# A change to a kernel

A Trainium2 kernel in raw Bass. Each change is traced through the code before it is run; then its result is given, and at the end why.

## The inputs

From the reference program:

~~~python
D_MODEL = 1024
BATCH = 1
SEQ = 256
DEPTH = 2
HEAD_DIM = 128
N_MEM_TOK = 256
MEM_HEADS = 4
MEM_W = MEM_HEADS * HEAD_DIM
A_GROUPS = ((128, 1), (512, 4), (2048, 16))
N_A_GROUPS = len(A_GROUPS)
A_HEADS = 8
A_W = A_HEADS * HEAD_DIM
B_Q_HEADS = 8
B_KV_HEADS = 2
B_GROUP = B_Q_HEADS // B_KV_HEADS
B_W = B_Q_HEADS * HEAD_DIM
B_KV_W = B_KV_HEADS * HEAD_DIM
MIX_W = A_W
BRANCH_W = MIX_W + MEM_W
IN_A = 3 * N_A_GROUPS * A_W + MEM_W + BRANCH_W
IN_B = B_W + 2 * B_KV_W + MEM_W + BRANCH_W
ROPE_THETA = 500000.0
ROT_DIM_A = HEAD_DIM // 4
AXIAL_THETA = 10000.0
GRID_W = 64
Q_BLOCK = 128
EPS = 1e-6
N_A = (DEPTH + 1) // 2
N_B = DEPTH // 2
HEAD_DIM_2 = 64
ROPE_THETA_2 = 10000.0
A_KV_HEADS = 2
A_WINDOW = 128
B_HEADS = 4
IDX_HEADS = 4
IDX_DIM = 64
IDX_TOPK_MAX = 256
IDX_W_SCALE = (IDX_HEADS * IDX_DIM) ** -0.5
C_HEADS = 4
C_NOPE = 64
C_ROPE = 32
C_V = 64
C_Q_RANK = 256
C_KV_RANK = 128
A_Q = A_HEADS * HEAD_DIM_2
A_KV = A_KV_HEADS * HEAD_DIM_2
B_KV = HEAD_DIM_2
def setup_inputs(seed=0):
    out = dict(first_inputs(seed))
    for name, value in second_inputs(seed + 1).items():
        if name != "x":
            out[name + "_2"] = value
    return out
def setup_inputs(seed=0):
    import zlib
    import numpy as np
    out = dict(_drawn_inputs(seed))
    spreads = {}
    factors = {'norm_g': 3.528,
     'mem_norm_g': 8.0,
     'mem_qn_g': 8.0,
     'mem_kn_g': 7.062,
     'qn_a': 8.0,
     'kn_a': 8.0,
     'qn_b': 8.0,
     'kn_b': 8.0,
     'attn_sinks_2': 22.945,
     'c_q_norm_g_2': 8.0,
     'c_kv_norm_g_2': 8.0}
    for name, (base, spread) in spreads.items():
        noise = np.random.default_rng([zlib.crc32(name.encode()), seed]).standard_normal(out[name].shape)
        drawn = base * np.exp(spread * noise) if base else spread * noise
        out[name] = __import__('jax').numpy.asarray(drawn.astype(out[name].dtype))
    for name, factor in factors.items():
        out[name] = (out[name] * factor).astype(out[name].dtype)
    return out
~~~

## The kernel

This version passes the check below. Parts that the changes do not touch are left out, as marked.

~~~python
TOK, D, P = 256, 1024, 128
BIG = 1e30
MARK = -3e38
def constants():
    import numpy as np
    f = np.float32
    parts, cols, at = ([], []), {}, [0, 0]
    def put(name, a, n=0):
        a = np.ascontiguousarray(a, dtype=f).reshape(P, -1)
        cols[name] = (at[n], at[n] + a.shape[1])
        at[n] += a.shape[1]
        parts[n].append(a)
# ... lines 13 to 44 left out
def program(nc, t, out, cols, keep):
# ... lines 46 to 50 left out
    AX = mybir.AxisListType.X
    MUL, ADD, SUB, MAX = ALU.mult, ALU.add, ALU.subtract, ALU.max
    ctx = ExitStack()
    with ctx:
# ... lines 55 to 66 left out
        def sem(name):
            return ctx.enter_context(nc.semaphore(name))
        class Queue:
            def __init__(self, name, engine):
                self.name, self.engine, self.sem, self.n, self.seen = name, engine, sem("s_" + name), 0, {}
            def wait(self, deps):
                for d in deps:
                    if d is None:
                        continue
                    s, v = d
                    if self.seen.get(id(s), 0) < v:
                        self.seen[id(s)] = v
                        self.engine.wait_ge(s, v)
            def now(self):
                return (self.sem, self.n)
            def op(self, fn, *deps):
                self.wait(deps)
                self.n += 1
                fn(self.engine).then_inc(self.sem, 1)
                return self.now()
            def quiet(self, fn, *deps):
                self.wait(deps)
                fn(self.engine)
            def chain(self, fn, *deps):
                return self.op(fn, self.now() if self.n else None, *deps)
            def enter(self, s):
                self.outside = (self.sem, self.n, dict(self.seen))
                self.sem, self.n = s, 0
            def leave(self):
                self.sem, self.n, self.seen = self.outside
        PE, DV, AC = Queue("pe", nc.tensor), Queue("dv", nc.vector), Queue("ac", nc.scalar)
        PO, SP = Queue("po", nc.gpsimd), Queue("sp", nc.sync)
        V = DV.chain
        class Loads:
            def __init__(self, name, queue=None):
                self.sem, self.n, self.queue = sem(name), 0, queue or SP
            def load(self, dst, src, *deps):
                self.queue.wait(deps)
                self.n += 16
                self.queue.engine.dma_start(dst, src).then_inc(self.sem, 16)
                return (self.sem, self.n)
# ... lines 108 to 119 left out
        def mm(o, lhsT, rhs, start, stop, *deps, last=False):
            fn = lambda e: e.matmul(o, lhsT, rhs, start=start, stop=stop)
            if last:
                return PE.op(fn, *deps)
            PE.quiet(fn, *deps)
        def tr(o, i, ident, *deps, last=False):
            fn = lambda e: e.transpose(o, i, ident)
            if last:
                return PE.op(fn, *deps)
            PE.quiet(fn, *deps)
# ... lines 130 to 138 left out
        X = sb("X", P, 2, D)
# ... lines 140 to 143 left out
        qT = sb("qT", P, 4, TOK)
        kT = sb("kT", P, 4, TOK)
        S = sb("S", P, 2, 4, TOK)
        PT = sb("PT", P, 2, 2, 4, P)
        Y = sb("Y", P, 2, 1536)
        G = sb("G", P, 2, 1536)
# ... lines 150 to 152 left out
        H2 = arena[:, :].rearrange("p (t c) -> p t c", t=2)
# ... lines 154 to 169 left out
        grow = sb("grow", 32, P, at=("qT", 0))
        NS = 3
        ring = [sb(f"ring{i}", P, 2048) for i in range(NS)] + [sb("ring_G", P, 2048, at=("G", 4096)), sb("ring_K", P, 2048, at=("mKT", 0))]
        NR = len(ring)
        ring_loads = [Loads(f"d_ring{i}") for i in range(NR)]
        ring_free, ring_last, ring_full = [None] * NR, [-1] * NR, [False] * NR
        ring_n = [0]
        def fetch(view, srcs, n_places):
# ... lines 178 to 182 left out
            for src in srcs:
                n = src.shape[2]
                tok = ring_loads[i].load(dst[:, :, at_:at_ + n], src, ring_free[i])
# ... lines 186 to 200 left out
        def rows_slab(w, k0):
            v = w[k0 * P:(k0 + 4) * P, :].rearrange("(k p) n -> p k n", p=P)
            return [(lambda r: r[:, :].rearrange("p (k n) -> p k n", k=2), [v[:, 2 * h:2 * h + 2, :]]) for h in range(2)]
        def rows_half(w):
            return [(lambda r: r[:, :].rearrange("p (k n) -> p k n", k=2), [w.rearrange("(k p) n -> p k n", p=P)])]
        plan = []
        OUT_ORDER, OUT_ORDER_1 = [0, 2, 1], [2, 0, 1]
        GATES_AFTER = {1: [0], 5: [2, 1]}
        UN = [(hb, g) for hb in range(2) for g in range(3)]
        wa = t["w_in_a"][0]
        plan += [("mk0", cols_slab(t["w_mem_kv"][0], 0, 512)), ("mv0", cols_slab(t["w_mem_kv"][0], 512, 1024))]
        for u, (hb, g) in enumerate(UN):
            for n in range(3):
                c = n * 3072 + g * 1024 + hb * 512
                plan.append((f"a{hb}{g}{n}", cols_slab(wa, c, c + 512)))
                if u == 5 and n == 0:
                    plan.append(("mq0", cols_slab(wa, 9216, 9728)))
            for n in GATES_AFTER.get(u, []):
                plan.append((f"g0{n}", cols_slab(wa, 9728 + 512 * n, 10240 + 512 * n)))
        plan += [(f"o0{n}", rows_slab(t["w_out"][0], 4 * n)) for n in OUT_ORDER]
        wb = t["w_in_b"][0]
        plan += [("mk1", cols_slab(t["w_mem_kv"][1], 0, 512)), ("mv1", cols_slab(t["w_mem_kv"][1], 512, 1024))]
        plan += [("mq1", cols_slab(wb, 1536, 2048)), ("bkv", cols_slab(wb, 1024, 1536)), ("bq0", cols_slab(wb, 0, 512)),
                 ("bq1", cols_slab(wb, 512, 1024))]
        plan += [(f"g1{n}", cols_slab(wb, 2048 + 512 * n, 2560 + 512 * n)) for n in OUT_ORDER_1]
        plan += [(f"o1{n}", rows_slab(t["w_out"][1], 4 * n)) for n in OUT_ORDER_1]
        SPLITS = [(1024, 1476), (1476, 1892), (512, 1024), (0, 512)]
# ... lines 228 to 234 stand in the diff
                    plan.append((f"dn{l}{e - 1}", rows_half(t["w_down_2"][l, e - 1])))
            plan.append((f"dn{l}15", rows_half(t["w_down_2"][l, 15])))
        plan = [((name, h), half) for name, halves in plan for h, half in enumerate(halves)]
        started = {}
        at = [0]
        cut_quarters, taken = [], [0]
        def half_slab(n):
            key, (view, srcs) = plan[n]
            if key not in started:
                started[key] = fetch(view, srcs, NR if key[0][:2] in ("gu", "dn") else NS)
            return started[key]
        def cut_to(n):
            while len(cut_quarters) < min(n, 2 * len(plan)):
                q = len(cut_quarters)
                h = half_slab(q // 2)
                i = parts_n[0] % NQ
                parts_n[0] += 1
                k = h["t"].shape[1] // 2
                src = h["t"][:, (q % 2) * k:(q % 2 + 1) * k, :]
                w = src.shape[2]
                dst = [x[:, 0:k * w].rearrange("p (k n) -> p k n", k=k) for x in parts[i]]
                tok = split(src, dst, h["tok"], parts_free[i])
                if q % 2:
                    ring_free[h["i"]], ring_full[h["i"]] = tok, False
                cut_quarters.append((dst, tok, i))
        order = {key: n for n, (key, _) in enumerate(plan)}
        def quarter(name, h, q):
            n = 2 * order[name, h] + q
            assert n == taken[0]
            taken[0] += 1
            cut_to(n + NQ - 1)
            return cut_quarters[n]
        def ahead(name):
            n = order[name, 0]
            cut_to(2 * n + NQ - 1)
            for h in range(n, n + (NQ - 1) // 2 + NR):
                half_slab(h)
        def done_with(i, tok):
            parts_free[i] = tok
        def mm3(o, a, b, start, stop, *deps, last=False):
            for n, (x, y) in enumerate(((0, 0), (0, 1), (1, 0))):
# ... lines 276 to 281 stand in the diff
            return [d_mem[i].load(M0[:, i, :], t["mem"][0, i * P:(i + 1) * P, :], *deps) for i in range(2)]
        d_id.load(const[:, 0:keep], t["const"][:, 0:keep])
        d_id.load(grow[0:16, :], t["norm_g"].rearrange("l (k p) -> (l k) p", p=P))
        k_id = d_id.load(grow[16:32, :], t["mem_norm_g"].rearrange("l (k p) -> (l k) p", p=P))
        k_mem = load_mem()
        k_x = d_x.load(X[:, :, :], t["x"][0].rearrange("(t p) d -> p t d", p=P))
        k_const = d_const.load(const[:, keep:t["const"].shape[1]], t["const"][:, keep:])
        for h in range(NS):
            half_slab(h)
        row_at = {}
        r_at = [0]
        def row(names, ap, n):
            for m, name in enumerate(names):
                row_at[name] = (r_at[0] + m * n, r_at[0] + (m + 1) * n)
            a = r_at[0]
            r_at[0] += len(names) * n
            return d_rows.load(rows[:, a:r_at[0]], ap.rearrange("l n -> (l n)").unsqueeze(0).to_broadcast([P, len(names) * n]))
        row(["qa0", "qa1", "qa2"], t["qn_a"][0], P)
        row(["ka0", "ka1", "ka2"], t["kn_a"][0], P)
        row(["qb"], t["qn_b"], P)
        row(["kb"], t["kn_b"], P)
        row(["mq0", "mq1"], t["mem_qn_g"], P)
        row(["mk0", "mk1"], t["mem_kn_g"], P)
        k_rows = row(["rb"], t["router_bias_2"].unsqueeze(0), 16)
        def late_rows(dep):
            AC.wait([dep])
# ... lines 308 to 324 left out
        def rstd(ss, n, scale, eps, dep, meanwhile=None):
            v, y, a, r = small(n), small(n), small(n), small(n)
            ln = AC.op(lambda e: e.activation(y, ss, ACT.Ln, bias=K(eps), scale=scale), dep, k_id, DV.now())
# ... lines 328 to 347 left out
        def flip(src, n, dst, dep, gain=None, each=False):
            pair, toks = isinstance(dst, list), []
            for j0 in range(0, n, 2):
                b = att_bank()
                k = min(2, n - j0)
                for j in range(j0, j0 + k):
                    for i in range(2):
                        o = b.t[:, (j - j0) * TOK + i * P:(j - j0) * TOK + (i + 1) * P]
                        tok = tr(o, src(i, j), ident, dep, b.free, k_id, last=(j == j0 + k - 1 and i == 1))
                if gain is None:
                    o = b.t[:, 0:k * TOK].rearrange("p (j n) -> p j n", j=k)
                    if pair:
                        b.free = split(o, [d[:, j0:j0 + k, :] for d in dst], tok)
                    else:
                        b.free = AC.op(lambda e: e.activation(dst[:, j0:j0 + k, :], o, ACT.Copy), tok)
                else:
                    for j in range(j0, j0 + k):
                        o = b.t[:, (j - j0) * TOK:(j - j0 + 1) * TOK]
                        tok2 = AC.op(lambda e: e.activation(dst[0][:, j, :], o, ACT.Copy, scale=gain[:, j:j + 1]), tok, k_gcol)
                    for j in range(j0, j0 + k):
                        o = b.t[:, (j - j0) * TOK:(j - j0 + 1) * TOK]
                        b.free = DV.op(lambda e: e.scalar_tensor_tensor(
                            dst[1][:, j, :], o, gain[:, j:j + 1], dst[0][:, j, :].bitcast(F32), MUL, SUB), tok2)
                toks += [b.free] * k
            return toks if each else b.free
        def rms_rows(src, dst, dep):
            ss = small(2)
            for i in range(2):
                tok = AC.op(lambda e, i=i: e.activation(dst[:, i, :], src[:, i, :], ACT.Square, accum_out=ss[:, i:i + 1]), dep, DV.now(), PE.now())
# ... lines 377 to 426 left out
        def head_norm(buf, dep, n=4, gain=None, idx=None, half=None, off=0):
# ... lines 428 to 430 left out
            k = AC.op(lambda e: e.activation(sq, buf[:, :, off:off + w], ACT.Square), dep, DV.now())
# ... lines 432 to 449 left out
        class Unit:
            def __init__(self, i, nk, qh, kh, vh, dv, scale, mask, mx, den, emit, deps, vdep, sink=None):
                self.i, self.nk, self.qh, self.kh, self.vh, self.dv, self.scale, self.mask = i, nk, qh, kh, vh, dv, scale, mask
                self.mx, self.den, self.emit, self.deps, self.vdep, self.sink = mx, den, emit, deps, vdep, sink
                parity[0] ^= 1
                self.S, self.PT = S[:, parity[0], :, :], PT[:, parity[0], :, :, :]
            def scores(self):
                n, i = self.nk * P, self.i
                self.pair = [att_bank(), att_bank()]
                for s in range(4):
# ... lines 460 to 462 left out
                    tok = mm(o, self.qh(s)[:, i * P:(i + 1) * P], self.kh(s)[:, 0:n], True, m is None, b.free, *self.deps, last=(s % 2 == 1 and m is None))
# ... lines 464 to 485 left out
            def turn(self):
                self.ev = []
                for kt in range(self.nk):
                    b = att_bank()
                    if kt == 0:
                        self.bank = b
                    for s in range(4):
                        tok = tr(b.t[:, s * P:(s + 1) * P], self.S[:, s, kt * P:(kt + 1) * P], ident, self.ready, b.free, last=(s == 3))
                    dst = self.PT[:, kt, :, :].rearrange("p h q -> p (h q)")
                    if kt == 0:
# ... lines 496 to 499 left out
            def values(self):
                b = self.bank
                for s in range(4):
                    for kt in range(self.nk):
                        tok = mm(b.t[:, s * self.dv:(s + 1) * self.dv], self.PT[:, kt, s, :], self.vh(s, kt), kt == 0, kt == self.nk - 1,
                                 b.free, *self.ev, self.vdep, last=(s == 3 and kt == self.nk - 1))
                b.free = self.emit(b, tok, self)
        def run(units, between):
            for n, u in enumerate(units):
                u.scores()
                if n:
                    units[n - 1].turn()
                u.softmax()
                between(2 * n)
                if n:
                    units[n - 1].values()
                between(2 * n + 1)
            units[-1].turn()
            between(2 * len(units))
            units[-1].values()
        def masks(name, dst=None):
            dst = maskR if dst is None else dst
            return (dst, V(lambda e: e.tensor_copy(dst[:, :, :], K(name, 2)), k_const, PE.now() if PE.n else None))
        def normalized(dst, dv):
            def emit(b, tok, u):
                r = small(4)
                V(lambda e: e.reciprocal(r, u.den), u.ready)
                return V(lambda e: e.tensor_tensor(dst, b.t[:, 0:4 * dv].rearrange("p (h d) -> p h d", h=4),
                                                   bc(r.unsqueeze(2), [P, 4, dv]), MUL), tok)
            return emit
# ... lines 530 to 533 left out
        SC = float(P) ** -0.5
        def mem_rows(l):
            k = load_mem(PE.now()) if l else k_mem
            ss = small(2)
            for i in range(2):
                tok = AC.op(lambda e: e.activation(M1[:, i, :], M0[:, i, :], ACT.Square, accum_out=ss[:, i:i + 1]), k[i], PE.now() if l else None)
# ... lines 540 to 543 left out
        def mem_hidden(l, tok):
            return flip(lambda i, j: M0[:, i, j * P:(j + 1) * P], 8, mhT, tok, gain=gcol[:, 16 + 8 * l:24 + 8 * l], each=True)
        class Out:
            def __init__(self, names, lhsT, alpha):
                self.names, self.lhsT, self.alpha, self.deps = names, lhsT, alpha, {}
                self.steps, self.x = 4 * len(names), 0
            def step(self):
                x = self.x
                w, ready, place_ = quarter(self.names[x // 4], x % 4 // 2, x % 2)
                for i in range(2):
                    for n in range(2):
                        b = banks[2 * i + n]
                        self.tok = mm3(b.t[:, :], [z[:, x, i * P:(i + 1) * P] for z in self.lhsT], [z[:, 0, n * 512:(n + 1) * 512] for z in w],
                                       x == 0, x == self.steps - 1, self.deps[x], ready, b.free if x == 0 else None, last=True)
# ... lines 558 to 560 left out
            def can(self):
                return self.x in self.deps
            def finish(self):
# ... lines 564 to 567 left out
                for i in range(2):
                    for n in range(2):
                        b = banks[2 * i + n]
                        x = X[:, i, n * 512:(n + 1) * 512]
# ... lines 572 to 578 left out
        k = rms_rows(X, T0, k_x)
        fill(4)
        k_hT = flip(lambda i, j: T0[:, i, j * P:(j + 1) * P], 8, hT, k, gain=gcol[:, 0:8], each=True)
        def mem_keys(l, k_mk):
            t_k = head_norm(qkv[1][1], k_mk, gain=R(f"mk{l}"))
            fill(2)
            return flip(lambda i, j: qkv[1][1][:, i, j * P:(j + 1) * P], 4, mKT, t_k)
# ... lines 586 to 589 left out
        def gates(l):
# ... lines 591 to 597 left out
            k_silu[0] = DV.now()
            return [Proj(f"g{l}{n}", hT, 512, lambda i, n=n: G[:, i, n * 512:(n + 1) * 512], k_hT, DV.now(),
# ... lines 600 to 603 left out
        def mix_groups(hb):
# ... lines 605 to 609 left out
            V(lambda e: e.tensor_tensor(M, m3[:, 0, :], m3[:, 1, :], MAX), AC.now())
# ... lines 611 to 618 left out
            ys = Y[:, :, hb * 512:(hb + 1) * 512]
            q = PO if hb == 0 else DV
            k = DV.now()
# ... lines 622 to 628 left out
        def gated(o, n, names):
            c, at_ = slice(n * 512, (n + 1) * 512), 4 * names.index(n)
            k = V(lambda e: e.tensor_tensor(Y[:, :, c], Y[:, :, c], G[:, :, c], MUL))
            o.deps.update(enumerate(flip(lambda i, j: Y[:, i, n * 512 + j * P:n * 512 + (j + 1) * P], 4,
                                         [z[:, at_:at_ + 4, :] for z in yT], k, each=True), at_))
        def mem_units(l, qTm, kq, k_mv):
            return [Unit(i, 2, lambda s: qTm[:, s, :], lambda s: mKT[:, s, :], lambda s, kt: mV[:, kt, s * P:(s + 1) * P], P, SC, None,
                         *few(i), normalized(Y[:, i, 1024:1536].rearrange("p (h d) -> p h d", h=4), P), (kq, k_mKT), k_mv)
                    for i in range(2)]
        def unit_keys(u, now):
            g = UN[u][1]
            q, kk, _ = qkv[u % 2]
            t_q = head_norm(q, now[0].tok, idx=2 * g, half=16)
            t_k = head_norm(kk, now[1].tok, idx=2 * g + 1, half=16)
            kq = flip(lambda i, j: q[:, i, j * P:(j + 1) * P], 4, qT, t_q)
            fill(3)
            kk2 = flip(lambda i, j: kk[:, i, j * P:(j + 1) * P], 4, kT, t_k)
            return kq, kk2
        k_mix = None
        def group_units(u, kq, kk2, now):
# ... lines 649 to 651 left out
            return [Unit(i, 2, lambda s: qT[:, s, :], lambda s: kT[:, s, :], lambda s, kt: v[:, kt, s * P:(s + 1) * P], P, SC, mask,
                         mxA[:, g, i, :], denA[:, g, i, :], keep_group(i), (kq, kk2), now[2].tok) for i in range(2)]
        now = unit_projs(0)
        line.extend(now)
# ... lines 656 to 658 left out
        for p_ in now:
# ... lines 660 to 663 left out
        for u, (hb, g) in enumerate(UN):
# ... lines 665 to 668 left out
            kq, kk2 = unit_keys(u, now)
            units = group_units(u, kq, kk2, now)
# ... lines 671 to 673 left out
            if u == 4:
                t_m = head_norm(qkv[0][0], mq.finish(), gain=R("mq0"))
                mem = mem_units(0, qTm[0], None, k_mv)
                def between(n):
                    if n == 1:
                        kqm = flip(lambda i, j: qkv[0][0][:, i, j * P:(j + 1) * P], 4, qTm[0], t_m)
                        for m in mem:
                            m.deps = (kqm, k_mKT)
                    fill(1 - n % 2)
                run(units + mem, between)
# ... lines 684 to 686 left out
            elif u == 5:
# ... lines 688 to 695 left out
                run(units, between)
                mix_groups(hb)
                gated(o, 1, OUT_ORDER)
            else:
                run(units, lambda n: fill(1 - n % 2))
# ... lines 701 to 704 left out
            now = then
        wr = sb("wr", P, 8, 16)
        wr2 = [sb(f"wr{n}", P, 8, 16, dt=F32R) for n in "HL"]
        d_ln, d_u, d_late = Loads("d_ln", AC), Loads("d_u", AC), Loads("d_late", AC)
        def load_ln(l, n, dep):
            for x, w in enumerate("gb"):
                k = d_ln.load(lnw[:, x, :], t[f"ln{n}_{w}_2"][l].unsqueeze(0).to_broadcast([P, D]), dep)
            return k
        def load_u(l, dep):
            d_u.load(wuq[:, :, :], t["w_uq_2"][l].rearrange("(k p) n -> p k n", p=P), dep)
            return d_u.load(wukv[:, :], t["w_ukv_2"][l])
        k_late_rows = [None]
        def early_loads():
            k_late_rows[0] = late_rows(k_tables)
            d_late.load(const[:, keep:keep + t["const2"].shape[1]], t["const2"], k_tables)
            return d_late.load(wr[:, :, :], t["w_router_2"].rearrange("(k p) n -> p k n", p=P))
        k = mem_rows(1)
        tables(0, "cB", "sB", 64, ["qb", "kb"])
        k_tables = DV.now()
# ... lines 724 to 729 left out
        k = rms_rows(X, T0, k_x[1][1])
        fill(3)
        k_hT = flip(lambda i, j: T0[:, i, j * P:(j + 1) * P], 8, hT, k, gain=gcol[:, 8:16], each=True)
# ... lines 733 to 742 left out
        kqm = flip(lambda i, j: qkv[1][0][:, i, j * P:(j + 1) * P], 4, qTm[1], t_m)
        fill(1)
        t_k = head_norm(kvb, ps[0].finish(), n=2, idx=1, half=64)
        t_q = [head_norm(qkv[0][0], ps[1].finish(), idx=0, half=64)]
        fill(3)
        kk2 = flip(lambda i, j: kvb[:, i, j * P:(j + 1) * P], 2, kT, t_k)
        kq = [flip(lambda i, h: qkv[0][0][:, i, h * P:(h + 1) * P], 4, qT, t_q[0]), None]
        units = [Unit(i, 2, lambda s, j=j: (qT, qT2)[j][:, s, :], lambda s, j=j: kT[:, j, :],
                      lambda s, kt, j=j: kvb[:, kt, 256 + j * P:256 + (j + 1) * P], P, SC,
                      None, *few(2 * j + i), normalized(Y[:, i, j * 512:(j + 1) * 512].rearrange("p (h d) -> p h d", h=4), P),
                      (kq[j], kk2), ps[0].tok) for j in range(2) for i in range(2)]
        o = Out([f"o1{n}" for n in OUT_ORDER_1], yT, 1.0)
        k_early = early_loads()
        def between(n):
# ... lines 757 to 759 left out
            if n == 1:
                t_q.append(head_norm(qkv[0][1], ps[2].finish(), idx=0, half=64))
            if n == 4:
                kqb = flip(lambda i, h: qkv[0][1][:, i, h * P:(h + 1) * P], 4, qT2, t_q[1])
                for m in units[2:]:
                    m.deps = (kqb, kk2)
# ... lines 766 to 778 left out
        run(mem_units(1, qTm[1], kqm, k_mv) + units, between)
        k_ln_1 = load_ln(0, 1, t_q[1])
        k_u_1 = load_u(0, PE.now())
        gated(o, 1, OUT_ORDER_1)
        k_x = o.finish()
        HR = G
        QC, KVC, KF = qkv[0]
        cT = mKT
        yT2 = [sb("yT2H", P, 8, TOK, at=("hTL", 0), dt=F32R), sb("yT2L", P, 8, TOK, at=("T0", 0), dt=F32R)]
        qL, kL = sb("qL", P, 4, TOK, at=("hTH", 0)), sb("kL", P, 4, TOK, at=("hTH", 4096))
# ... lines 789 to 799 left out
        hid = [sb(f"hid{n}", P, 2, TOK, at=("S", 2048 * n), dt=F32R) for n in range(4)]
# ... lines 801 to 804 left out
        xg = [sb("xgH", P, 8, 512, at=("S", 0), dt=F32R), sb("xgL", P, 8, 512, at=("Y", 0), dt=F32R)]
        OH = sb("OH", P, 2, 512, at=("qT", 0), dt=F32R)
        OHT = sb("OHT", P, 2, 512, at=("kT", 0), dt=F32R)
        ys = [[sb(f"ys{g}{n}", P, D, at=(f"qkv{n}", 4096 * g) if g < 3 else ("arena", 4096 * n), dt=F32R) for n in range(2)] for g in range(4)]
        gh = [sb(f"gh{n}", P, 2, P, at=("arena", 8192 + 1024 * n), dt=F32R) for n in range(4)]
        def add_and_norm(i, k_ln, tok):
            st, mv = small(12), small(2)
            xs_ = [X[:, i, c * 512:(c + 1) * 512] for c in range(2)]
            for c, x in enumerate(xs_):
                b = banks[2 * i + c]
                b.free = DV.op(lambda e: e.scalar_tensor_tensor(x, x, ALPHA, b.t[:, :], MUL, ADD), tok[c])
            ks = [DV.op(lambda e: e.bn_stats(st[:, 6 * c:6 * c + 6], x), banks[2 * i + c].free) for c, x in enumerate(xs_)]
            tok = DV.op(lambda e: e.bn_aggr(mv, st), *ks)
            def centre():
                for c, x in enumerate(xs_):
                    ks[c] = DV.op(lambda e: e.scalar_tensor_tensor(x, x, mv[:, 0:1], lnw[:, 0, c * 512:(c + 1) * 512], SUB, MUL), tok, k_ln)
            r, k = rstd(mv[:, 1:2], 1, 1.0, "eps5", tok, centre)
            return [DV.op(lambda e: e.scalar_tensor_tensor(x, x, r[:, 0:1], lnw[:, 1, c * 512:(c + 1) * 512], MUL, ADD), ks[c], k)
                    for c, x in enumerate(xs_)]
        def add_norm_flip(k_ln, toks, then=None):
            k_x, each = [], []
            for i in range(2):
                k_x.append(add_and_norm(i, k_ln, toks[i]))
# ... lines 828 to 831 left out
        def flip_x(i, toks):
            each = []
            for j0 in (0, 4):
                b = att_bank()
                for j in range(4):
                    tok = tr(b.t[:, j * P:(j + 1) * P], X[:, i, (j0 + j) * P:(j0 + j + 1) * P], ident, toks[j0 // 4], b.free, last=(j == 3))
# ... lines 838 to 840 left out
        def rotate(src, dst, n, w, c, s, *deps):
            h = w // 2
            tmp = T0[:, :, 0:n * w].rearrange("p t (h d) -> p t h d", h=n)
            V(lambda e: e.tensor_tensor(dst, src, bc(K(c, 2).unsqueeze(2), [P, 2, n, w]), MUL), *deps)
            for x in range(2):
                V(lambda e, x=x: e.tensor_tensor(tmp[:, :, :, x * h:(x + 1) * h], src[:, :, :, (1 - x) * h:(2 - x) * h],
                                                 bc(K(s, 2)[:, :, x * h:(x + 1) * h].unsqueeze(2), [P, 2, n, h]), MUL))
            return V(lambda e: e.tensor_tensor(dst, dst, tmp, ADD))
        for l in range(2):
            if l == 0:
                k_ln, k_u, k_c2 = k_ln_1, k_u_1, k_early
            else:
                k_ln, k_u = load_ln(1, 1, DV.now()), load_u(1, PE.now())
# ... lines 854 to 857 left out
            hp = [Proj(f"h{l}{n}", hT, b_ - a, lambda i, a=a, b_=b_: H2[:, i, a:b_], k_xT, DV.now()) for n, (a, b_) in enumerate(SPLITS)]
            line.extend(hp)
            def heads(buf, a, n):
                return buf[:, :, a:a + 64 * n].rearrange("p t (h d) -> p t h d", d=64)
            rotate(heads(H2, 1152, 5), heads(HR, 1024, 5), 5, 64, "cH", "sH", hp[0].finish(), k_c2)
            t_i = V(lambda e: e.tensor_copy(HR[:, :, 1344:1408], HR[:, :, 1280:1344]))
            wi = few_w[:, :]
            V(lambda e: e.tensor_scalar(wi.rearrange("p (t h) -> p t h", t=2), H2[:, :, 1472:1476], 0.0625, None, MUL))
            fill(3)
            kq = flip(lambda i, j: HR[:, i, 1024 + j * P:1024 + (j + 1) * P], 2, qI, t_i)
            kk2 = flip(lambda i, j: HR[:, i, 1280:1408], 1, kI, t_i)
            k_h = hp[1].finish()
            ss4 = small(4)
            for i in range(2):
                for n, (a, w) in enumerate(((1476, 256), (1732, 128))):
                    tok = AC.op(lambda e: e.activation(T0[:, i, 512 + 256 * n:512 + 256 * n + w], H2[:, i, a:a + w], ACT.Square,
                                                       accum_out=ss4[:, 2 * n + i:2 * n + i + 1]), k_h, DV.now())
# ... lines 875 to 877 left out
            for i in range(2):
                for a, w, r, g in ((1476, 256, r1, "cq"), (1732, 128, r2, "ck")):
                    tok = V(lambda e: e.scalar_tensor_tensor(H2[:, i, a:a + w], H2[:, i, a:a + w], r[:, i:i + 1], R(f"{g}{l}"), MUL, MUL), k_late_rows[0])
            t_l = tok
            for i in range(2):
                n = P * (i + 1)
                u = Unit(i, i + 1, lambda s: qI[(s // 2) * 64:(s // 2) * 64 + 64, s % 2, :],
                         lambda s: kI[(s // 2) * 64:(s // 2) * 64 + 64, 0, :], None, 64, 1.0, None, None, None, None, (kq, kk2), None)
# ... lines 886 to 896 left out
            kc = flip(lambda i, j: H2[:, i, 1476 + j * P:1604 + j * P], 3, cT, t_l)
            k_h = hp[2].finish()
# ... lines 899 to 902 left out
                    tok = mm(b.t[:, 0:384], cT[:, k_, i * P:(i + 1) * P], wuq[:, k_, :], k_ == 0, k_ == 1, kc, k_u, b.free, last=(k_ == 1))
                b.free = k_qc = AC.op(lambda e: e.activation(QC[:, i, 0:384], b.t[:, 0:384], ACT.Copy), tok)
            pb_ = proj_banks()
            for i in range(2):
                b = pb_[i]
                tok = mm(b.t[:, :], cT[:, 2, i * P:(i + 1) * P], wukv[:, :], True, True, kc, k_u, b.free, last=True)
                b.free = k_kvc = AC.op(lambda e: e.activation(KVC[:, i, :], b.t[:, :], ACT.Copy), tok)
            t_a = rotate(heads(H2, 512, 2), heads(HR, 512, 2), 2, 64, "cH", "sH", k_h)
            rotate(heads(H2, 768, 5), heads(HR, 640, 5), 5, 64, "cH", "sH")
            t_b = V(lambda e: e.tensor_copy(HR[:, :, 960:1024], HR[:, :, 896:960]))
            fill(2)
            q4 = QC[:, :, 0:384].rearrange("p t (h d) -> p t h d", h=4)
            kf = KF[:, :, 0:384].rearrange("p t (h d) -> p t h d", h=4)
            V(lambda e: e.tensor_copy(kf[:, :, :, 0:64], KVC[:, :, :].rearrange("p t (h d) -> p t h d", h=4)[:, :, :, 0:64]), k_qc, k_kvc)
            kr = T0[:, :, 512:544].rearrange("p t (h d) -> p t h d", h=1)
            rotate(H2[:, :, 1860:1892].rearrange("p t (h d) -> p t h d", h=1), kr, 1, 32, "cR", "sR")
            V(lambda e: e.tensor_copy(kf[:, :, :, 64:96], bc(kr, [P, 2, 4, 32])))
            qr = T0[:, :, 512:640].rearrange("p t (h d) -> p t h d", h=4)
            rotate(q4[:, :, :, 64:96], qr, 4, 32, "cR", "sR")
            t_c = V(lambda e: e.tensor_copy(q4[:, :, :, 64:96], qr))
            fill(1)
            kk2 = flip(lambda i, j: HR[:, i, 512:640], 1, kT, t_a)
            kqs = flip(lambda i, j: HR[:, i, 640 + j * P:640 + (j + 1) * P], 2, qI, t_b)
# ... lines 926 to 934 stand in the diff
                    for j in (j0, j0 + 1):
                        for i in range(2):
                            o = (j - j0) * TOK + i * P
                            tok = tr(b.t[0:96, o:o + P], src[:, i, 96 * j:96 * j + 96], ident, t_c, b.free, last=(j > j0 and i == 1))
                    b.free = AC.op(lambda e: e.activation(
# ... lines 940 to 946 stand in the diff
                for _ in range(rounds):
                    V(lambda e: e.max(top[:, i, :], w))
                    V(lambda e: e.match_replace(w, top[:, i, :], w, MARK))
            def best_mask(i):
                n = P * (i + 1)
                w = W[:, i, 0:n]
                V(lambda e: e.tensor_scalar(w, w, MARK / 2, -BIG, ALU.is_gt, MUL))
                return V(lambda e: e.tensor_tensor(mB[:, i, 0:n], w, K("mC", 2)[:, i, 0:n], ADD))
            def by_pairs(i):
                def emit(b, tok, u):
                    r = small(4)
                    V(lambda e: e.reciprocal(r, u.den), u.ready)
                    y = Y[:, i, 512:768].rearrange("p (b a d) -> p a b d", a=2, b=2)
                    for x in range(2):
                        k = V(lambda e: e.tensor_tensor(
                            y[:, x, :, :], b.t[:, 128 * x:128 * x + 128].rearrange("p (b d) -> p b d", b=2),
# ... lines 963 to 998 stand in the diff
            while o.x < o.steps:
                o.step()
            line.clear()
            b_router, t_router = banks[0], [None]
            def router(i, k_xT):
                for k_ in range(8):
                    t_router[0] = mm3(b_router.t[:, 16 * i:16 * i + 16], [z[:, k_, i * P:(i + 1) * P] for z in hT], [z[:, k_, :] for z in wr2],
                                      k_ == 0, k_ == 7, k_xT[k_], k_wr, b_router.free, last=(k_ == 7))
            k_x, k_xT = add_norm_flip(k_ln, [[banks[2 * i + n].ready for n in range(2)] for i in range(2)], router)
            k_xT = k_xT[1][7]
            k_ln = load_ln(l, 2, DV.now())
            k_xs = split(X[:, :, :], [z[:, :, :] for z in xs], k_x[1][1], rest=PO)
            b, tok = b_router, t_router[0]
            n32 = [small(32) for _ in range(4)]
            v32 = [a.rearrange("p (t e) -> p t e", t=2) for a in n32]
            v43 = [a.rearrange("p (t g e) -> p t g e", t=2, g=4) for a in n32]
            tok = b.free = AC.op(lambda e, b=b: e.activation(n32[0], b.t[:, 0:32], ACT.Exp, scale=-1.0), tok, DV.now())
            V(lambda e: e.tensor_scalar(n32[0], n32[0], 1.0, None, ADD), tok)
            V(lambda e: e.reciprocal(n32[0], n32[0]))
            V(lambda e: e.tensor_tensor(v32[1], v32[0], bc(R("rb").unsqueeze(1), [P, 2, 16]), ADD))
            pr = small(48).rearrange("p (t g x) -> p t g x", t=2, g=4)
            b4 = v43[1]
# ... lines 1021 to 1031 left out
            t_ge = DV.now()
# ... lines 1033 to 1037 left out
            go = small(8)
            V(lambda e: e.tensor_scalar(go, ge, BIG, -BIG, MUL, ADD))
            V(lambda e: e.tensor_tensor(v43[1], v43[1], bc(g3(go).unsqueeze(3), [P, 2, 4, 4]), ADD))
            rank, most = small(12), small(1)
            b_rank.free = V(lambda e: e.tensor_copy(rank, b_rank.t[:, 0:12]), t_rank)
            V(lambda e: e.tensor_reduce(most, rank[:, 8:12], AX, MAX))
            t_n = V(lambda e: e.tensor_copy(count[:, :], most[0:1, :]))
            V(lambda e: e.tensor_tensor(rank[:, 0:8], rank[:, 0:8], go, ADD))
            t_oh = V(lambda e: e.tensor_tensor(OH[:, :, :].rearrange("p t (g n) -> p (t g) n", g=4), bc(K("slot").unsqueeze(1), [P, 8, P]),
                                               bc(rank[:, 0:8].unsqueeze(2), [P, 8, P]), ALU.is_equal))
            for i in range(2):
                V(lambda e, i=i: e.max(top[:, i, :], v32[1][:, i, :]))
                V(lambda e, i=i: e.memset(top[:, i, 2:8], -BIG))
                V(lambda e, i=i: e.match_replace(v32[2][:, i, :], top[:, i, :], v32[1][:, i, :], MARK))
            V(lambda e: e.tensor_scalar(n32[2], n32[2], MARK / 2, None, ALU.is_le))
            V(lambda e: e.tensor_scalar(n32[1], n32[1], -BIG / 2, None, ALU.is_gt))
            V(lambda e: e.tensor_tensor(n32[2], n32[2], n32[1], MUL))
            V(lambda e: e.tensor_tensor(n32[0], n32[0], n32[2], MUL))
            ws = small(2)
            V(lambda e: e.tensor_reduce(ws, v32[0], AX, ADD))
            V(lambda e: e.reciprocal(ws, ws))
            t_g = V(lambda e: e.tensor_tensor(SG[:, :, :], v32[0], bc(ws.unsqueeze(2), [P, 2, 16]), MUL))
            def finish(toks):
# ... lines 1061 to 1068 stand in the diff
                b = att_bank()
                for i in range(2):
                    tok = tr(b.t[0:16, i * P:(i + 1) * P], SG[:, i, :], ident, t_g, b.free, last=(i == 1))
                k_gT = b.free = AC.op(lambda e, b=b: e.activation(gT[:, :], b.t[0:16, 0:TOK], ACT.Copy), tok)
                k_gb, PE_hid = [None, None], [None, None]
                def up(e_):
                    bg, bu = att_bank(), att_bank()
                    for q in range(4):
                        w, ready, place_ = quarter(f"gu{l}{e_}", q // 2, q % 2)
                        for n, b in ((0, bg), (1, bu)):
                            for f_ in range(2):
                                for k_ in range(2):
                                    b.ready = tok = mm3(
                                        b.t[:, f_ * TOK:(f_ + 1) * TOK], [z[:, k_, n * 256 + f_ * P:n * 256 + f_ * P + P] for z in w],
                                        [z[:, 2 * q + k_, :] for z in hT], q + k_ + f_ == 0, 2 * q + k_ == 7 and f_ == 1,
                                        k_xT, ready, b.free, last=(k_ == 1))
                        done_with(place_, tok)
                    return bg, bu
                def act(e_, bg, bu):
                    g = T0[:, 0, 0:512]
                    ex = T0[:, 1, 0:512]
                    t1 = AC.op(lambda e: e.activation(g, bg.t[:, :], ACT.Copy), bg.ready, DV.now())
                    t2 = bg.free = AC.op(lambda e: e.activation(ex, bg.t[:, :], ACT.Exp, scale=-1.0), bg.ready, DV.now())
# ... lines 1092 to 1098 left out
                def gate_row(e_):
                    b = att_bank()
                    tok = mm(b.t[:, 0:TOK], ident[0:16, e_:e_ + 1].to_broadcast([16, P]), gT[:, :], True, True, k_gT, b.free, last=True)
                    k_gb[e_ % 2] = b.free = AC.op(lambda e, b=b: e.activation(GB[:, e_ % 2, :], b.t[:, 0:TOK], ACT.Copy), tok, DV.now())
# ... lines 1103 to 1123 left out
                finish([[PE.now()] * 2] * 2)
# ... lines 1125 to 1215 left out
            every = (PE, DV, AC)
            for q in every + (SP,):
                q.wait([t_n] + [x.now() for x in every if q is not SP and (q is DV or x is not DV)])
            E = mybir.EngineType
            n_most = nc.values_load(count[0:1, 0:1], engines=[E.PE, E.DVE, E.Activation, E.SP], min_val=0, max_val=TOK)
            def way(name, emit):
                for q in every:
                    q.enter(sem(f"{name}{l}_{q.name}"))
                emit()
                for q in every + (SP,):
                    q.wait([x.now() for x in every if q is not SP or l == 1] + (ring_free if q is SP else []))
                for q in every:
                    q.leave()
                SP.seen = {k: v for k, v in SP.seen.items() if k in outside_sems}
                for b in banks:
                    b.free = None
                ring_free[:] = [None] * NR
                parts_free[:] = [None] * NQ
                cut_quarters[:] = [(dst, None, i) for dst, _, i in cut_quarters]
            held = [started, ring_free, ring_last, ring_full, cut_quarters, taken, parts_n, parts_free, ring_n]
            before = [x.copy() for x in held]
            counts = [x.n for x in ring_loads]
            seen = dict(SP.seen)
            outside_sems = set(seen) | {id(x.sem) for x in every}
            with nc.If(n_most > P):
                way("all", all_experts)
            n_after = (ring_n[0], len(cut_quarters), [x.n for x in ring_loads])
            for x, y in zip(held, before):
                if isinstance(x, dict):
                    x.clear()
                    x.update(y)
                else:
                    x[:] = y
            for x, n in zip(ring_loads, counts):
                x.n = n
            SP.seen = dict(seen)
# ... lines 1252 to 1261 stand in the diff
def kernel(**inputs):
    import concourse.bacc as bacc
    import numpy as np
    from concourse import mybir
    from concourse.bass_utils import run_bass_kernel_spmd
    nc = bacc.Bacc("TRN2", target_bir_lowering=False, num_devices=1, dynamic_dma_scratch_size=1024)
    table, table2, cols, keep = constants()
    arrays = {f"in_{n}": np.ascontiguousarray(inputs[n]) for n in NAMES}
    arrays["in_const"], arrays["in_const2"] = table, table2
    f32 = mybir.dt.float32
    t = {n[3:]: nc.dram_tensor(n, a.shape, f32, kind="ExternalInput").ap() for n, a in arrays.items()}
    out = nc.dram_tensor("out", (1, TOK, D), f32, kind="ExternalOutput").ap()
    program(nc, t, out, cols, keep)
    r = run_bass_kernel_spmd(nc, [arrays], core_ids=[0])
    return r.results[0]["out"]
~~~

## The check

Each version is built for the chip and then run in the instruction-level simulator with its race detector on. The run must end, and the outputs must be finite and agree with the reference within bounds. A version can fail by a data race, a semaphore race, a deadlock, NaN or inf, wrong values, a read of memory that it has not written, or a refusal by the build. The simulator fills memory that was never written with NaN and refuses most reads of bytes that still belong to an earlier tile.

## Change 1, to the kernel above

~~~diff
--- before.py
+++ after.py
@@ -228,7 +228,8 @@
         for l in range(2):
             w2 = t["w_in_2"][l]
             plan += [(f"h{l}{n}", cols_slab(w2, a, b)) for n, (a, b) in enumerate(SPLITS)]
-            plan += [(f"p{l}{n}", rows_slab(t["w_out_2"][l], 4 * n)[::1 - 2 * n]) for n in range(2)]
+            halves = rows_slab(t["w_out_2"][l], 0) + rows_slab(t["w_out_2"][l], 4)
+            plan += [(f"p{l}0", [halves[3], halves[0]]), (f"p{l}1", [halves[1], halves[2]])]
             for e in range(16):
                 plan.append((f"gu{l}{e}", gate_up(e, l)))
                 if e:
@@ -276,6 +277,7 @@
                 tok = mm(o, a[x], b[y], start and n == 0, stop and n == 2, *deps, last=last and n == 2)
             return tok
         nc.scalar.preload_act_table_set("natural_log_exp_and_others")
+        d_out = Loads("d_out")
         d_id, d_const, d_rows = Loads("d_id"), Loads("d_const", AC), Loads("d_rows", AC)
         d_x, d_mem = Loads("d_x", AC), [Loads(f"d_mem{i}") for i in range(2)]
         def load_mem(*deps):
@@ -926,9 +928,6 @@
             kks = flip(lambda i, j: HR[:, i, 896:1024], 1, kI, t_b)
             mask, mask_c = masks("mW"), masks("mC", maskC)
             k_h = hp[3].finish()
-            for x in range(2):
-                t_a = rotate(heads(H2, 256 * x, 4), HR[:, :, 0:512].rearrange("p t (j x d) -> p t j x d", j=4, x=2)[:, :, :, x, :], 4, 64, "cH", "sH",
-                             k_h)
             def flip96(src, dst):
                 for j0 in (0, 2):
                     b = att_bank()
@@ -940,7 +939,6 @@
                         dst[0:96, j0:j0 + 2, :], b.t[0:96, :].rearrange("p (j n) -> p j n", j=2), ACT.Copy), tok)
                 return b.free
             kq3, kk3 = flip96(QC, qL), flip96(KF, kL)
-            kq = flip(lambda i, j: HR[:, i, j * P:(j + 1) * P], 4, qT, t_a)
             def best(i, rounds):
                 n = P * (i + 1)
                 w = W[:, i, 0:n]
@@ -963,36 +961,45 @@
                             bc(r[:, 2 * x:2 * x + 2].unsqueeze(2), [P, 2, 64]), MUL), tok)
                     return k
                 return emit
-            units = [Unit(i, i + 1, lambda s, x=x: qT[64 * x:64 * x + 64, s, :], lambda s, x=x: kT[64 * x:64 * x + 64, 0, :],
+            windowed = [Unit(i, i + 1, lambda s, x=x: qT[64 * x:64 * x + 64, s, :], lambda s, x=x: kT[64 * x:64 * x + 64, 0, :],
                           lambda s, kt, x=x: H2[:, kt, 640 + 64 * x:704 + 64 * x], 64, 0.125, mask, *few(2 * x + i),
-                          normalized(Y[:, i, 256 * x:256 * x + 256].rearrange("p (h d) -> p h d", h=4), 64), (kq, kk2), None,
+                          normalized(Y[:, i, 256 * x:256 * x + 256].rearrange("p (h d) -> p h d", h=4), 64), (), None,
                           sink=R(f"sink{l}")[:, 4 * x:4 * x + 4]) for x in range(2) for i in range(2)]
-            units += [Unit(i, i + 1, lambda s: qL[0:96, s, :], lambda s: kL[0:96, s, :], lambda s, kt: KVC[:, kt, s * P + 64:s * P + 128], 64,
+            units = [Unit(i, i + 1, lambda s: qL[0:96, s, :], lambda s: kL[0:96, s, :], lambda s, kt: KVC[:, kt, s * P + 64:s * P + 128], 64,
                            96.0 ** -0.5, mask_c, *few(i), normalized(Y[:, i, 768:1024].rearrange("p (h d) -> p h d", h=4), 64),
-                           (kq3, kk3), k_kvc) for i in range(2)]
+                           (kq3, kk3), k_kvc) for i in range(2)] + windowed
             chosen = [mB, None]
             units += [Unit(i, i + 1, lambda s: qI[(s // 2) * 64:(s // 2) * 64 + 64, s % 2, :],
                            lambda s: kI[(s // 2) * 64:(s // 2) * 64 + 64, 0, :], lambda s, kt: H2[:, kt, 1088:1152], 64, 0.125, chosen,
                            *few(2 + i), by_pairs(i), (kqs, kks), None) for i in range(2)]
             k_wr = split(wr[:, :, :], [z[:, :, :] for z in wr2], k_c2) if l == 0 else k_wr
             o = Out([f"p{l}{n}" for n in range(2)], yT2, ALPHA)
+            t_free = [None]
             def outputs(a, n, at_):
                 o.deps.update(enumerate(flip(lambda i, j: Y[:, i, (a + j) * P:(a + j + 1) * P], n,
                                              [z[:, at_:at_ + n, :] for z in yT2], DV.now(), each=True), at_))
             def between(n):
+                if n == 0:
+                    for x in range(2):
+                        t_q = rotate(heads(H2, 256 * x, 4), HR[:, :, 0:512].rearrange("p t (j x d) -> p t j x d", j=4, x=2)[:, :, :, x, :],
+                                     4, 64, "cH", "sH", k_h)
+                    kq = flip(lambda i, j: HR[:, i, j * P:(j + 1) * P], 4, qT, t_q)
+                    t_free[0] = kq
+                    for u in windowed:
+                        u.deps = (kq, kk2)
                 if n < 8:
                     best(n // 4, 2)
                 if n == 8:
                     best_mask(0)
                     chosen[1] = best_mask(1)
-                if n == 9:
-                    outputs(0, 4, 0)
+                if n == 5:
+                    outputs(6, 2, 0)
                     line.append(o)
                 if n == 13:
-                    outputs(6, 2, 4)
+                    outputs(0, 4, 2)
                 fill(1)
-            ring_free[NS:] = [PE.now()] * 2
             run(units, between)
+            ring_free[NS:] = [t_free[0]] * 2
             for h in range(2):
                 half_slab(order[f"gu{l}0", 0] + h)
             outputs(4, 2, 6)
@@ -1061,8 +1068,9 @@
                 if l == 0:
                     add_norm_flip(k_ln, toks)
                 else:
+                    d_out.n = 0
                     for i in range(2):
-                        add_and_norm(i, k_ln, toks[i])
+                        d_out.load(out[0, i * P:(i + 1) * P, :], X[:, i, :], add_and_norm(i, k_ln, toks[i])[1])
             def all_experts():
                 for q in every:
                     q.wait([k_xs])
@@ -1252,10 +1260,7 @@
             with nc.Else():
                 way("few", by_groups)
             assert n_after == (ring_n[0], len(cut_quarters), [x.n for x in ring_loads])
-        d_out = Loads("d_out")
-        for i in range(2):
-            k_out = d_out.load(out[0, i * P:(i + 1) * P, :], X[:, i, :])
-        SP.wait([k_out])
+        SP.wait([(d_out.sem, d_out.n)])
 NAMES = ["x", "mem", "norm_g", "mem_norm_g", "w_mem_kv", "mem_qn_g", "mem_kn_g", "w_out", "w_in_a", "qn_a", "kn_a", "w_in_b",
          "qn_b", "kn_b", "w_in_2", "attn_sinks_2", "c_q_norm_g_2", "c_kv_norm_g_2", "w_uq_2", "w_ukv_2", "w_out_2", "ln1_g_2",
          "ln1_b_2", "w_router_2", "router_bias_2", "w_gate_2", "w_up_2", "w_down_2", "ln2_g_2", "ln2_b_2"]
~~~

### Trace

1. Hunks in order.
   - Plan: the eight `w_out_2` row chunks are regrouped into `p{l}0`, `p{l}1`.
   - `d_out` is created early.
   - The query `rotate` pair (H2 0:512, HR 0:512, T0) and the flip into `qT` leave the straight-line part and enter `between(0)`.
   - Unit order becomes latent units, windowed, chosen; windowed `deps` start as `()`.
   - `outputs(6,2,0)` moves to n == 5 and `outputs(0,4,2)` to n == 13.
   - `ring_free[NS:]` is set after `run`, to an ACT token.
   - The output DMAs move into `finish`, and the tail wait changes.

2. Does the weight order match yT2? `rows_slab(.., 0)` gives chunks 0-1 and 2-3; `rows_slab(.., 4)` gives 4-5 and 6-7. The plan order is `halves[3], halves[0], halves[1], halves[2]`, so chunks 6,7,0,1,2,3,4,5. yT2 slot 0-1 gets Y chunks 6,7; slots 2-5 get 0..3; `outputs(4, 2, 6)` puts 4,5 in slots 6-7. Step x takes `quarter(names[x // 4], x % 4 // 2, x % 2)`, one chunk each. All eight agree.

3. Are the Y columns written before being flipped? `run` emits values of unit n-1 between `between(2n)` and `between(2n+1)`. Latent units are 0 and 1; unit 1's values come at n=2, before `between(5)`, and they write Y 768:1024, chunks 6,7. Windowed units are 2..5; unit 5's values come at n=6, before `between(13)`, and write Y 0:512. Chosen unit 6 finishes at n=7 and unit 7 after the loop, before `outputs(4, 2, 6)`. `DV.now()` in `outputs` covers the normalizing writes, which are DV ops.

4. Is the chosen mask ready? Unit 6's softmax precedes `between(12)`; `best_mask` ran at n == 8. `best` still runs two rounds for each n in 0..7, four calls per i. The mask contents are unchanged.

5. Windowed `deps`: set in `between(0)`, while unit 2's scores are emitted at n=2. PE reads `self.deps` then, so it waits on `(kq, kk2)`. `vdep` is None for H2 640:768. The kq chain is PE flip after `t_q`, DV after `k_h` (hp[3], later than hp[2]); the earlier `t_a` already waited hp[2]. The reads are ordered.

6. The moved rotate. First trip x=0: DV writes HR heads 0,2,4,6 and uses T0[:, :, 0:256] as temporary; second trip x=1 the rest, all chained by `V`. Unit 0, issued before, reads qL/kL at hTH, maskC and KVC, none of them HR, T0 or H2 0:512. The `qT` write comes from ACT after its transpose token, behind older PE readers in PE completion order. T0 is reused by yT2L only from `between(5)`, after the rotation. yT2H takes hTL; hp[3] had finished its PE reads before the run, and ACT waits a later PE token. `kq` and `t_q` are locals of `between`, and no later printed line needs them outside except through `t_free`.

7. Parity of S and PT. Construction is windowed (4), latent (2), chosen (2). Starting at parity 0 the values are 1,0,1,0 / 1,0 / 1,0. Execution order latent, windowed, chosen gives 1,0,1,0,1,0,1,0. Neighbours still alternate, and the indexer loop before consumes two.

8. The `few` slots: the new sequence is 0,1,0,1,2,3,2,3, so reuse distance falls from four to two. Can unit 2 overwrite unit 0's den early? Unit 0's reciprocal is emitted in `values` at n=1 on DV; unit 2's softmax follows at n=2. Its row maximum is presumably on DV in the chain and its exponential needs that maximum, though those softmax lines are left out. The first block's `run(mem_units + units)` uses `few` 0,1 then 0,1 through the same Unit methods, and the order reciprocal, maximum, exponential would close it.

9. Out's accumulation. `line.append(o)` at n == 5 opens banks 0..3. Steps: n=5 takes x=0, n=6 takes x=1, n=7..12 find x=2 not in `deps`, n=13..16 take x=2..5. After the run x is 6. Before the change: 9..14 took x=0..5, then x=6 was not in `deps` at 15 and 16, so the not-ready case was already exercised. The end count, and therefore weight-cut and ring state at the two explicit `half_slab` calls, is identical. The matmul group stays open longer; the skill page on PSUM says a second first matmul in the same bank and quadrant breaks an open group. Attention work already overlapped the open group at n=9..16 through `att_bank`, so the bank sets are presumably disjoint; the allocator lines are left out.

10. Ring reuse. ring_G covers G bytes 4096..12288; HR[:, 1, 0:512] is bytes 6144..8192, read by the kq transposes. The new token is the last ACT copy of that flip, which waited on the last transpose. PE matmuls complete in order, so every earlier HR and cT read is covered, including what the old `PE.now()` covered. Could a gu half be fetched into ring 3 or 4 inside `run`, with the old free value? The furthest cut is from x=5: `cut_to(n + NQ - 1)`, reaching quarter 5 + NQ - 2 of the p group. The gu quarters start at 8, so this needs NQ of at least 5. NQ is in a left-out line. The explicit `half_slab` calls after the run fit a smaller NQ, but this stays open.

11. Output DMAs. In `finish` at l == 1, `d_out.n = 0`, then i=0 gives 16 and i=1 gives 32. The second branch traces again from 0, also to 32; only one branch runs. The final wait is (sem, 32), the sum of both DMAs, with no intermediate wait that mixed completions could meet. `d_out.sem` has no entry in `SP.seen`, so the wait is emitted outside the If. SP is in the engine list of `values_load`.

12. Token `[1]` of `add_and_norm(i)` is the DV op on columns 512:1024. DV is a strict queue and each op increments once, so that count includes the op on 0:512. X[:, 0, :] is not written by `add_and_norm(1)`. Nothing printed writes X after `finish` at l == 1. `Loads` defaults to SP, a plain SBUF to HBM copy with matching dtypes, which is legal.

13. Bank held from `turn` to `values`: in even `between(n)` flips could rotate onto it, but the only even-n flip is n=0, where no unit is turned yet. The n=5 and n=13 flips follow `values`.

14. Weighing. No printed line yields a fault. The riskiest new access is the ring_G refill over HR after the moved query flip, closed by `ring_free[NS:] = [t_free[0]] * 2` provided no gu fetch starts within `run`. Second is the shorter reuse of `few`. The forecast is that the version passes, with the residual doubt being a data race through NQ.

Verdict before the run: it passes the check (chance of passing: 80 in 100).

### Result

The version failed with a data race.

~~~text
RaceCondition: Single-core race (core 0)
WRITE(ring_G_88) without proper synchronization with prior op READ(G_64) which is PE instruction #2805, but this WRITE is only synchronized with PE instructions through #2779. The current op is SDMA packets on HWDGE queue of SP (qSPDynamicHW) engines 0,1,2,3,4,5,6,7,8,9,10,11,12,13,14,15 (#97 on engine 0).
Prior Instruction I-6040 :  PE Matmult out=[dt.float32@bank7_set+128:[[512, 128], [1, 128]]] in=[dt.float32@const_49_set:[[2502, 128], [1, 128]], dt.float32@G_64_set+2048:[[3072, 128], [1, 128]]] start_tensor_calc=True stop_tensor_calc=True is_transpose=True tile_size=(128, 128) tile_position=(0, 0)  update:S[s_pe]++1
Current Instruction I-6713 :  SP DMACopy out=[dt.float32@ring_G_88_set:[[2048, 128], [512, 4], [1, 256]]] in=[dt.float32@in_w_gate_2_set:[[256, 128], [32768, 4], [1, 256]]] queue=qSPDynamicHW mode=Copy oob_is_err=True cce_op=AluOpType.bypass single_packet=False ant_dge_precooked=True  update:S[d_ring3]+=16
~~~

## Trying a fix

The message's prior read, PE #2805 at `G_64_set+2048`, is element 1536 + 512: the second transpose of `HR[:, i, 512:640]` for `kk2`. The write is a `w_gate_2` load into `ring_G` under `d_ring3`, ordered only behind PE #2779. A load holding `t_free[0]` would follow the later query transposes and thus #2805. So a gate fetch took place 3 inside `run`, likely through the cut-ahead that step 10 left open. The change set it off by moving `ring_free[NS:]` behind `run(units, between)`, leaving the old value for that fetch. Both places need their token before such a fetch, and place 3 after the moved query flip; `between(0)`, where `kq` is made, supplies both. The later assignment must go, since it would overwrite newer release tokens.

~~~diff
--- before.py
+++ after.py
@@ -975,5 +975,4 @@
             k_wr = split(wr[:, :, :], [z[:, :, :] for z in wr2], k_c2) if l == 0 else k_wr
             o = Out([f"p{l}{n}" for n in range(2)], yT2, ALPHA)
-            t_free = [None]
             def outputs(a, n, at_):
                 o.deps.update(enumerate(flip(lambda i, j: Y[:, i, (a + j) * P:(a + j + 1) * P], n,
@@ -985,5 +984,5 @@
                                      4, 64, "cH", "sH", k_h)
                     kq = flip(lambda i, j: HR[:, i, j * P:(j + 1) * P], 4, qT, t_q)
-                    t_free[0] = kq
+                    ring_free[NS:] = [kq] * 2
                     for u in windowed:
                         u.deps = (kq, kk2)
@@ -1000,5 +999,4 @@
                 fill(1)
             run(units, between)
-            ring_free[NS:] = [t_free[0]] * 2
             for h in range(2):
                 half_slab(order[f"gu{l}0", 0] + h)
~~~

Every fetch after the query flip now waits for its last ACT copy, which follows all earlier PE reads of `HR` and `cT`. No weight step is opened between `run` starting and that assignment, and the token needs no later load, so no deadlock follows. Counts and space are unchanged. The remaining risk is a fault hidden behind the first, in the reordered units, the `few` slots or the output DMAs inside the branches. Chance of passing: 85 in 100.

The patched version passed the check.

The pass confirms that the fault was a fetch made inside `run` with the old entry. Which call made it stays a guess at left-out lines, and the patched version was not run on a chip. The patch cures the fault and keeps the whole reordering. "Every fetch after the query flip now waits for its last ACT copy" is too wide: the assignment reaches only `ring_free[NS:]`, places 3 and 4. That the later assignment "would overwrite newer release tokens" is not shown either: it holds only if a half in place 3 or 4 has been cut before `run` ends, which depends on left-out lines.

## Why change 1 failed

The rule, from the Trainium skill's overview page and the message, is that unsynchronised access to the same memory is a hazard. Before the change, `ring_free[NS:] = [PE.now()] * 2` stood ahead of `run` and behind all the PE reads of HR and cT, so a prefetch inside `run` into place 3 or 4 waited for them. A later `half_slab` call for a started half issues nothing, so it brings no wait. A chip could transpose weights as keys (not run).

The trace in hindsight. Step 10 went wrong. It asked the right question, "Could a gu half be fetched into ring 3 or 4 inside `run`, with the old free value?", then tested only `cut_to` and found that NQ must be at least 5. It never visited `ahead`, whose loop `for h in range(n, n + (NQ - 1) // 2 + NR)` covers at least five halves, while the two p slabs hold four; where `ahead` is called is left out. It also took the `half_slab` calls after `run` as a hint of a smaller NQ, although `if key not in started` makes such a call a harmless repeat when the half has already been fetched, so it says nothing about NQ.

The diff itself showed the danger: the change took away a guard that stood before `run`. Step 10 gave a byte range only for `HR[:, 1, 0:512]` and held earlier HR reads covered by the late token, which no fetch made inside `run` could carry. Step 14 made its closure conditional on the unproved point and still forecast a pass. Step 9's claim that the ring state is identical also missed the changed free tokens.

To carry over. When an assignment that guards buffer reuse moves past a region that prefetches, follow every path that can start a fetch there, and check whether a later call on an already started key issues anything.
